# A change to a kernel

A Trainium2 kernel in raw Bass. Each change is traced through the code before it is run; then its result is given, and at the end why.

## The inputs

From the reference program:

~~~python
D_MODEL = 1024
BATCH = 1
SEQ = 256
DEPTH = 1
MIX_WIDTH = D_MODEL
MLSTM_WIDTH = MIX_WIDTH // 2
MLSTM_HEADS = 4
MLSTM_HEAD_DIM = MLSTM_WIDTH // MLSTM_HEADS
MLSTM_CHUNK = 128
MLSTM_M_INIT = -1e30
HYENA_WIDTH = MIX_WIDTH - MLSTM_WIDTH
HYENA_GROUPS = 4
HYENA_GROUP_DIM = HYENA_WIDTH // HYENA_GROUPS
HYENA_ORDER = 2
HYENA_DIRS = 2
HYENA_BANDS = 16
HYENA_EMB_DIM = 1 + 2 * HYENA_BANDS
HYENA_FILTER_HIDDEN = 64
HYENA_WINDOW_SHIFT = 0.05
HYENA_SLOW_DECAY = -math.log(1e-2) / 1.5
HYENA_FAST_DECAY = -math.log(1e-2) / 0.3
SHORT_CONV = 3
N_GATE_COLS = 4 * MLSTM_HEADS
PROJ_COLS = 4 * MLSTM_WIDTH + N_GATE_COLS + (HYENA_ORDER + 1) * HYENA_WIDTH
N_EXPERTS = 16
EC_CAPACITY_FACTOR = 2
EXPERT_FF = 2 * D_MODEL
RMS_EPS = 1e-6
DEPTH_2 = 2
CTX_LEN = 256
GRID_W = 64
HEAD_DIM = 64
NA_HEADS = 6
NA_WIN_ROWS = 8
NA_WIN_COLS = 16
GLA_HEADS = 4
GLA_DK = 32
GLA_DV = 64
GLA_RANK = 16
GLA_GATE_NORM = 16.0
GLA_CHUNK = 64
GQA_Q_HEADS = 6
GQA_KV_HEADS = 2
Q_BLOCK = 128
def setup_inputs(seed=0):
    out = dict(first_inputs(seed))
    for name, value in second_inputs(seed + 1).items():
        if name != "x":
            out[name + "_2"] = value
    return out
def setup_inputs(seed=0):
    import zlib
    import numpy as np
    out = dict(_drawn_inputs(seed))
    spreads = {}
    factors = {'g_mix': 4.938,
     'conv_qk_b': 23.071,
     'mlstm_norm_g': 8.0,
     'hy_freq': 3.54,
     'hyena_norm_g': 5.263,
     'g_ffn': 3.836,
     'g_final': 3.102,
     'ctx_2': 4.089,
     'b_ada_2': 5.517,
     'na_rpb_2': 64.0,
     'gla_wa2_2': 6.03,
     'gla_ba_2': 57.158,
     'gla_norm_w_2': 8.0,
     'gqa_qnorm_w_2': 8.0,
     'gqa_knorm_w_2': 8.0}
    for name, (base, spread) in spreads.items():
        noise = np.random.default_rng([zlib.crc32(name.encode()), seed]).standard_normal(out[name].shape)
        drawn = base * np.exp(spread * noise) if base else spread * noise
        out[name] = jnp.asarray(drawn.astype(out[name].dtype))
    for name, factor in factors.items():
        out[name] = (out[name] * factor).astype(out[name].dtype)
    return out
~~~

## The kernel

This version passes the check below. Parts that the changes do not touch are left out, as marked.

~~~python
from contextlib import ExitStack
import concourse.bass as bass
from concourse import mybir
import numpy as np
ALU = mybir.AluOpType
ACT = mybir.ActivationFunctionType
AX = mybir.AxisListType
F32 = mybir.dt.float32
P = 128
D = 1024
KD = D // P
T = 256
TT = T // P
W = 512
# ... lines 15 to 34 left out
def offsets(parts):
    at, out = 0, {}
    for name, width in parts:
        out[name] = (at, at + width)
        at += width
    return out, at
TABLES1 = [("ident", 128), ("ones", 128), ("tri_f", 128), ("tri_b", 128), ("neg_f", 128), ("neg_b", 128),
           ("before", 128), ("slots", CAP), ("dft_c", 512), ("dft_s", 512), ("dft_n", 256), ("idft_c", 512),
# ... lines 43 to 48 stand in the diff
    t = {}
# ... lines 50 to 92 left out
    for m in (32, 16, 8, 4, 2):
        a, b = np.arange(P)[:, None] % 32, np.arange(32)[None]
        lv.append((a // m == b // m) & (a // (m // 2) != b // (m // 2)))
# ... lines 96 to 102 stand in the diff
    bands = np.linspace(1e-4, 15, 16, dtype=np.float32)[None]
    z = np.concatenate([t, np.cos(bands * w), -np.sin(bands * w)], -1)
    return np.ascontiguousarray(z.T.astype(np.float32))
def build(nc, I, out):
    ctx = ExitStack()
    with ctx:
        def sb(name, shape):
            return ctx.enter_context(nc.sbuf_tensor(name, shape, F32))
        def sem(name):
            return ctx.enter_context(nc.semaphore(name))
# ... lines 113 to 118 stand in the diff
        XC = sb("XC", [P, KD, 2 * T])
        xT = XC[:, :, 0:T]
        arena = sb("arena", [P, 28700])
        def at(start, *shape):
            n = int(np.prod(shape))
            v = arena[:, start:start + n]
            if len(shape) == 2:
                v = v.rearrange("p (a b) -> p a b", b=shape[1])
            if len(shape) == 3:
                v = v.rearrange("p (a b c) -> p a b c", b=shape[1], c=shape[2])
            return v
        def pc(name, j=0, n=1):
            a = pcol[name][0] + j
            return par[:, a:a + n]
        def tb(name):
            return tab[:, slice(*tcol[name])]
# ... lines 135 to 146 left out
        hxp = at(9216, 12, T + 2)
# ... lines 148 to 155 left out
        hxc = at(18472, 12, T)
# ... lines 157 to 181 left out
        rmx = at(28128, TT)
# ... lines 183 to 189 stand in the diff
        diag = at(4096, NE, P)
# ... lines 191 to 199 left out
        ysb = at(18216, D)
# ... lines 201 to 206 stand in the diff
        A2, B2, AB_ = at(2272, 8, 2), at(2288, 8, 2), at(2312, 8)
        nm, sm = at(2304, 4), at(2308, 4)
        U = at(2400, KD, 2 * T)
        ex = at(2400, 2, 2 * T)
        hat = at(3424, 2, 2, T)
        AT = at(4448, 8, T)
        naq, nak, nav = at(6496, 3, 2 * T), at(8032, 3, 2 * T), at(9568, 4, 384)
        glq, glk, glv, glg = at(11104, 2 * T), at(11616, 2 * T), at(12128, 4, T), at(13152, 2, 2 * T)
        gllr, gaq, gav = at(14176, 2 * T), at(14688, 5, 2 * T), at(17248, 4, P)
        rtmp = gllr[:, 0:T]
# ... lines 217 to 222 stand in the diff
        sarg, khat, qe = at(27616, 4, T), at(27616, 2, T), at(28128, 2, T)
# ... lines 224 to 229 left out
        def open_bank(pe, name):
            n = len(place)
            assert name not in place, name
            b, use = place[name] = (n % NB, n // NB)
            if use:
                pe.wait_ge(free[b], use)
            return ps[b]
        def close_bank(ins, name):
            ins.then_inc(full[place[name][0]], 1)
        def read_bank(eng, name):
            b, use = place[name]
            eng.wait_ge(full[b], use + 1)
            return ps[b]
        def chain(eng, own):
            said = {}
            def count(s):
                said[s.name] = said.get(s.name, 0) + 1
                return said[s.name]
            def step(ins, sem=None, frees=None):
                if frees is not None:
                    b, use = place[frees]
                    sem, value = free[b], use + 1
                else:
                    sem = sem or own
                    value = count(sem)
                ins.then_inc(sem, 1)
                eng.wait_ge(sem, value)
            def tell(sem):
                count(sem)
                eng.sem_inc(sem, 1)
            return step, tell
        s_x = sem("x_loaded")
        s_load = sem("tables_loaded")
        s_fil = sem("filter_inputs_loaded")
# ... lines 264 to 270 stand in the diff
        ks_ready, kspec_ready = sem("filters_ready"), sem("filter_spectra_ready")
        sq_ready, root_ready, h_ready = sem("squares_ready"), sem("roots_ready"), sem("h_ready")
        qk_evac, hx_evac, o_evac = sem("qk_evacuated"), sem("hx_evacuated"), sem("o_gate_ready")
        v_ready = sem("v_ready")
        conv_ready, qk_ready = sem("qk_convolved"), sem("qk_ready")
        z_ready, zt_ready, y_ready = sem("z_ready"), sem("z_by_token_ready"), sem("y_spectrum_ready")
# ... lines 277 to 296 left out
        (s_tab2, s_ww, c_ready, c2_ready, u_ready, proj_ready, zb_ready, gsq_ready, groot_ready, gnorm_ready,
         rope_ready, abs_ready, log_ready, sarg_ready, sexp_ready, khat_ready, qe_ready, ktok_ready,
         lev_arg, lev_exp, lev_ready, lev_used, atc_ready, at_ready, og_ready,
# ... lines 300 to 306 stand in the diff
            return w.rearrange("(k p) n -> p k n", p=P)[:, a:a + n, :]
        w_ada, w_in, w_out = I["w_ada"][0], I["w_in"][0], I["w_out"][0]
# ... lines 309 to 316 stand in the diff
# ... lines 317 to 340 left out
        STREAMS = [[0, 1], [0]]
        RUNS = [[0, 1], [2]]
        LEVELS = [256, 128, 64, 32, 16, 8, 4, 2, 1]
# ... lines 344 to 368 left out
        def pe_second(pe, take, release, release_with):
            mm, tr = nc.tensor.matmul, nc.tensor.transpose
            for l in range(2):
# ... lines 372 to 420 left out
                for t in range(4):
                    b = open_bank(pe, f"na_v{t}{L}")
# ... lines 423 to 437 stand in the diff
                    close_bank(mm(b[:, 0:T], tb2("rope_r"), gaq[:, c, 0:T], start=True, stop=True), f"rot{c}{L}")
# ... lines 439 to 450 left out
                for si, st in enumerate(STREAMS[l]):
                    run = RUNS[l][si]
# ... lines 453 to 456 left out
                    for n, m_ in enumerate(LEVELS):
                        if m_ > 1:
                            pe.wait_ge(lev_ready, 8 * run + n + 1)
# ... lines 460 to 483 left out
                        if m_ not in (64, 1):
                            m.then_inc(lev_used, 1)
                    if st == 0:
                        pe.wait_ge(qe_ready, l + 1)
                    for c in range(2):
                        b = open_bank(pe, f"go{c}{st}{L}")
                        if c == 0:
                            pe.wait_ge(at_ready, run + 1)
# ... lines 492 to 590 left out
        def _(pe):
# ... lines 592 to 599 left out
            def release(ins):
                ins.then_inc(drained, 1)
                freed.append((drained, 1 + sum(s is drained for s, _ in freed)))
# ... lines 603 to 635 left out
            pe.wait_ge(s_load, 32)
# ... lines 637 to 708 left out
            for t in range(TT):
                for d in range(2):
                    o = b[:, 8 * t + 4 * d:8 * t + 4 * d + 4]
                    whole = (t == 1) == (d == 0)
                    if whole:
# ... lines 714 to 720 stand in the diff
                for t in range(TT):
# ... lines 722 to 728 stand in the diff
# ... lines 729 to 734 left out
            for d in range(2):
                for t in range(TT):
                    for hp in range(2):
                        b = open_bank(pe, f"num{d}{t}{hp}")
                        ss = [s for s in range(TT) if (s <= t if d == 0 else s >= t)]
                        for i in range(2):
                            for s in ss:
# ... lines 742 to 748 stand in the diff
                for h in range(H):
                    m = nc.tensor.transpose(b[:, P * h:P * h + P], hs[:, H * t + h, :], ident)
# ... lines 751 to 763 stand in the diff
# ... lines 764 to 769 left out
                    if f == 0:
# ... lines 771 to 777 stand in the diff
                    for i in range(2):
                        for f in range(TT):
                            for r in range(2):
                                ch = P * (2 * c + i)
                                m = mm(b[:, T * i:T * i + T], Y[:, 2 * r + f, ch:ch + P], idft["cs"[r]][:, f, :],
# ... lines 783 to 789 stand in the diff
            pe.wait_ge(ym_ready, 1)
            pe.wait_ge(yh_ready, 1)
            for j in range(2):
                w = take(f"out{j}")
                for i in range(2):
# ... lines 795 to 800 stand in the diff
# ... lines 801 to 803 left out
            for t in range(TT):
                for half in range(2):
                    b = open_bank(pe, f"ht{t}{half}")
# ... lines 807 to 817 stand in the diff
# ... lines 818 to 876 left out
        def act_mixers(act, step, tell):
            def a(out_, in_, f, **kw):
# ... lines 879 to 886 stand in the diff
            act.wait_ge(s_load, 32)
# ... lines 888 to 924 left out
            for m in range(12):
# ... lines 926 to 928 left out
                step(a(hxp[:, m, 1:T + 1], b[:, T * i:T * i + T], ACT.Identity, bias=pc("b_hx", m)),
                     frees=name if i else None)
            tell(hx_evac)
# ... lines 932 to 949 stand in the diff
            step(a(rst, sst, ACT.Sqrt, scale=1.0 / P, bias=tb("eps")), ss_ready)
            ada2()
            for o in range(2):
                for t in range(TT):
                    name = f"zt{o}{t}"
# ... lines 955 to 973 stand in the diff
                    step(a(htok[:, t, 512 * half:512 * half + 512], b[:], ACT.Copy), frees=f"ht{t}{half}")
# ... lines 975 to 980 stand in the diff
                tell(xs_ready)
            for g2 in range(2):
                b = read_bank(act, f"ct{g2}")
                step(a(CT[:, 2 * g2:2 * g2 + 2, :], b[:].rearrange("p (a b) -> p a b", a=2), ACT.Copy), frees=f"ct{g2}")
                tell(ct_ready)
            with act.Fori(0, GROUPS) as i:
                def silu(u):
                    act.wait_ge(gate_done, i * UNITS + (u + 1))
                    a(sg[:, u % 2, :], ps[u % 2][:, 0:P], ACT.Silu).then_inc(sg_ready, 1)
                silu(0)
                for u in range(UNITS):
                    if u + 1 < UNITS:
                        silu(u + 1)
                    act.wait_ge(tr_done, i * UNITS + (u + 1))
                    a(hdT[:, u % 2, :], ps[4][:, 0:P], ACT.Copy).then_inc(hdt_ready, 1)
            root("ssf")
        def modulated(dve, step, tell, gain, scale, shift, k, src):
            v = nc.vector
# ... lines 999 to 1004 stand in the diff
            for j in range(KD):
                step(stt(out=hT[:, j, :], in0=src[:, j, :], scalar=A1[:, j:j + 1], in1=rs, op0=ALU.mult, op1=ALU.mult))
                step(ts(hT[:, j, :], hT[:, j, :], shift[:, j:j + 1], None, ALU.add))
            tell(h_ready)
        def dve_mixers(dve, step, tell):
            v = nc.vector
            tt, ts, stt = v.tensor_tensor, v.tensor_scalar, v.scalar_tensor_tensor
# ... lines 1012 to 1019 left out
            ada1, ada2 = (ada_steps(tiles, lambda name, j: None, turned) for tiles in (ADA1, ADA2))
            dve.wait_ge(s_load, 32)
# ... lines 1022 to 1066 left out
            modulated(dve, step, tell, pc("g_mix", 0, 8), mod[:, 8:16], mod[:, 0:8], 1, xT)
            dve.wait_ge(s_row, 64)
            step(v.memset(vtok, 1.0))
# ... lines 1070 to 1075 stand in the diff
                    step(stt(out=dst, in0=src[:, j:j + T], scalar=pc(wname, n * j + m), in1=dst, op0=ALU.mult, op1=ALU.add))
# ... lines 1077 to 1091 left out
            step(stt(out=ab, in0=fi, scalar=-1.0, in1=fi, op0=ALU.mult, op1=ALU.max))
# ... lines 1093 to 1108 stand in the diff
                    s8 = src[:, t].rearrange("p d h -> p (d h)")
# ... lines 1110 to 1112 left out
            for t in range(TT):
                for d in range(2):
# ... lines 1115 to 1117 left out
                        step(v.tensor_reduce(MF[:, 1 - t, d, :], b3, AX.X, ALU.max))
# ... lines 1119 to 1125 stand in the diff
            step(tt(EM, FI, MX, ALU.add), mx_ready)
            diagonals(MX)
            for t in range(TT):
                for d in range(2):
                    name = f"mrow{d}{t}"
                    b3 = read_bank(dve, name)[:].rearrange("p (h s) -> p h s", h=H)
                    for s in range(TT):
# ... lines 1133 to 1136 left out
                        last = s == (1 if (d == 1 or t == 1) else 0)
# ... lines 1138 to 1144 stand in the diff
                for d in range(2):
# ... lines 1146 to 1159 left out
            for d in range(2):
                for t in range(TT):
                    for hp in range(2):
# ... lines 1163 to 1169 left out
                        for i in range(2):
                            o = hs[:, H * t + 2 * hp + i, :]
                            fr = name if i else None
                            if d == 0:
# ... lines 1174 to 1185 stand in the diff
                    step(stt(out=yT[:, h, P * t:P * t + P], in0=b[:, P * h:P * h + P], scalar=pc("mlstm_norm_g", h),
                             in1=sgo[:, h, P * t:P * t + P], op0=ALU.mult, op1=ALU.mult), frees=f"ym{t}" if h == 3 else None)
            tell(ym_ready)
# ... lines 1189 to 1195 stand in the diff
                    kb = KB[:, o, :] if f == 0 else kr
                    step(tt(ta, kr, re[:], ALU.mult))
                    step(tt(tc, ki, im[:], ALU.mult))
                    step(tt(Y[:, f, :], ta, tc, ALU.subtract))
# ... lines 1200 to 1206 stand in the diff
                    for i in range(2):
                        g = 2 * c + i
                        z = hxc[:, 8 + g, :]
# ... lines 1210 to 1223 left out
            for j in range(4):
                b = read_bank(dve, f"mix{j}")
                for i in range(2):
# ... lines 1227 to 1236 stand in the diff
            step(tt(logit, logit, bc(rmx, 2, TT, NE), ALU.subtract), lg_max)
            dve.wait_ge(lg_exp, 1)
            step(v.tensor_reduce(rsm, logit, AX.X, ALU.add))
            step(v.reciprocal(rsm, rsm))
# ... lines 1241 to 1246 stand in the diff
                    R = read_bank(dve, name)[:].rearrange("p (e t) -> p e t", e=4)
                    for i in range(TT):
                        mine = bc(aff[:, i, 4 * g:4 * g + 4], 2, 4, P)
                        fr = name if i else None
                        if i == j:
                            step(tt(cmp2, R, mine, ALU.is_equal))
                            step(tt(cmp2, cmp2, bc(tb("before"), 1, 4, P), ALU.mult))
                        step(tt(cmp_, R, mine, ALU.is_ge if j < i else ALU.is_gt), frees=fr)
# ... lines 1255 to 1260 stand in the diff
                step(tt(selg[:, t], sel[:, t], bc(aff[:, t, :], 2, NE, CAP), ALU.mult))
# ... lines 1262 to 1266 left out
            with dve.Fori(0, GROUPS) as i:
                v.tensor_copy(xcur, xs[:, :, bass.ts(i, P)]).then_inc(xcur_ready, 1)
# ... lines 1269 to 1273 left out
                for n in range(2):
                    v.tensor_copy(ysb[:, W * n:W * n + W], ps[5 + n][:]).then_inc(y_evac, 1)
# ... lines 1276 to 1291 left out
        def act_second(act, step, tell):
            a = nc.scalar.activation
            def evac(name, dst, f=ACT.Copy, n=None, width=P, **kw):
                b = read_bank(act, name)
                src = b[0:width, 0:n] if n else b[:]
                if len(dst.shape) == 3:
                    src = src.rearrange("p (a b) -> p a b", a=dst.shape[1])
                step(a(dst, src, f, **kw), frees=name)
# ... lines 1300 to 1308 left out
            for l in range(2):
                L = str(l)
                nq = (2 - l) * T
# ... lines 1312 to 1333 left out
                def square(c):
                    n = nq if c < 3 else 2 * T
                    step(a(gsq[:, c % 2, 0:n], gaq[:, c, 0:n], ACT.Square), gsq_ready)
# ... lines 1337 to 1349 stand in the diff
                act.wait_ge(sarg_ready, l + 1)
                step(a(sarg, sarg, ACT.Exp), sexp_ready)
                evac("kt" + L, ktok)
                tell(ktok_ready)
                for si, st in enumerate(STREAMS[l]):
                    run = RUNS[l][si]
                    for n in range(8):
                        act.wait_ge(lev_arg, 8 * run + n + 1)
                        step(a(ex[:, n % 2, :], ex[:, n % 2, :], ACT.Exp), lev_exp)
                    if run:
                        act.wait_ge(og_ready, run)
# ... lines 1361 to 1363 left out
                act.wait_ge(og_ready, RUNS[l][-1] + 1)
# ... lines 1365 to 1389 left out
                def norm_roots(r):
# ... lines 1391 to 1398 left out
                    if n < 3:
                        for k in range(KD):
                            act.wait_ge(xhat_ready, KD * n + k + 1)
# ... lines 1402 to 1409 left out
        def dve_second(dve, step, tell):
            v = nc.vector
            tt, ts, stt = v.tensor_tensor, v.tensor_scalar, v.scalar_tensor_tensor
            dve.wait_ge(s_x, 32)
            for l in range(2):
                L = str(l)
                nq = (2 - l) * T
                mod2 = mod2s[:, l]
                if l == 0:
                    for k in range(KD):
# ... lines 1420 to 1433 stand in the diff
                    x = gaq[:, c, 0:T]
                    step(tt(x, x, tb2("rope_c"), ALU.mult))
                    step(tt(x, x, rtmp, ALU.add))
# ... lines 1437 to 1457 left out
                for si, st in enumerate(STREAMS[l]):
                    run = RUNS[l][si]
                    b0, b1 = B[:, 0, T * st:T * st + T], B[:, 1, T * st:T * st + T]
                    def args(n):
                        m = LEVELS[n]
                        h = m // 2
                        c, d, ek, eq = (x.rearrange("p (n m) -> p n m", m=m) for x in (b0, b1, ex[:, n % 2, 0:T], ex[:, n % 2, T:2 * T]))
                        mid0, mid1 = (bc(x, 2, T // m, h) for x in (c[:, :, h - 1], d[:, :, h]))
                        step(tt(ek[:, :, 0:h], mid0, c[:, :, 0:h], ALU.subtract))
# ... lines 1467 to 1485 stand in the diff
                        lv = dgt[:, 0:384].rearrange("p (t x) -> p t x", t=2)
                        step(tt(lv, b[:, 0:384].rearrange("p (t x) -> p t x", t=2), bc(lvmask, 1, 2, 192), ALU.mult), frees=name)
# ... lines 1488 to 1498 stand in the diff
                        o = og[:, c, T * st:T * st + T]
                        step(v.tensor_copy(o, b[:, 0:T]), frees=f"go{c}{st}{L}")
# ... lines 1501 to 1583 left out
# ... lines 1584 to 1604 stand in the diff
                             (w3[0:64, :], I["hy_w3"][0]), (hhp[0:64, 0:3], I["hy_cols"]),
                             (dlt, I["hy_deltas"].to_broadcast([P, 4 * W]))):
                sp.dma_start(dst, src).then_inc(s_fil, 16)
            sp.dma_start(par[:], I["params"]).then_inc(s_load, 16)
            sp.dma_start(tab[:], I["tables1"]).then_inc(s_load, 16)
            sp.dma_start(xT, I["xT"].rearrange("(k p) t -> p k t", p=P)).then_inc(s_x, 16)
            def load(n):
                if n >= RING:
                    sp.wait_ge(*freed[n - RING])
                sp.dma_start(slot(n, stream[n][1]), stream[n][1]).then_inc(landed[n % RING], 16)
            for n in range(RING):
                load(n)
            sp.dma_start(bv, I["b_v"].to_broadcast([P, W])).then_inc(s_row, 16)
            sp.dma_start(bg, I["b_gates"].to_broadcast([P, NG])).then_inc(s_row, 16)
            sp.dma_start(wg, cols(w_in, 4 * W, NG)).then_inc(s_row, 16)
            sp.dma_start(wr, cols(I["w_router"][0], 0, NE)).then_inc(s_row, 16)
            for n in range(RING, n_before):
                load(n)
            def load_moe(m, i, ahead=0):
                v, s, _ = moe_slot(m)
                kind, u = moe[m - RING]
                before = (m < RING)
                if ahead or not before:
                    sp.wait_ge(moe_done[kind], i * UNITS + (u + 1))
                sp.dma_start(v, moe_source(*moe[m], i + ahead)).then_inc(s, 16)
            sp.dma_start(XC[:, :, T:2 * T], I["ctxT"].rearrange("(k p) t -> p k t", p=P)).then_inc(s_x, 16)
            for m in range(RING):
                sp.wait_ge(*freed[n_before - RING + m])
# ... lines 1633 to 1640 left out
            for n in range(n_before + GROUPS * len(moe), len(stream)):
                name, src = stream[n]
                if name == "na_q0":
# ... lines 1644 to 1649 stand in the diff
                        sp.wait_ge(o_ready, 1)
                    for half in range(2):
                        src_ = bass.AP(I["rpb"].tensor, (l * 42) * P, [[1, 64], [P, 42 - half], [1, 64]])
                        sp.dma_start(WW[64 * half:64 * half + 64, half:42, :], src_).then_inc(s_ww, 16)
                sp.wait_ge(*freed[n - RING])
                v = slot(n, src)
                if len(src.shape) == 4:
                    for h in range(2):
                        sp.dma_start(v[:, :, 256 * h:256 * h + 256], src[:, :, h, :]).then_inc(landed[n % RING], 16)
                else:
                    sp.dma_start(v, src).then_inc(landed[n % RING], 16)
            sp.wait_ge(out_ready, 1)
            sp.dma_start(out.rearrange("(k p) t -> p k t", p=P), xT).then_inc(s_out, 16)
            sp.wait_ge(s_out, 16)
_DIRECT = ["w_ada", "w_in", "w_out", "hy_w1", "hy_w2", "hy_w3", "hy_deltas", "w_router", "w_gate", "w_up", "w_down",
           "w_ada_2", "w_in_2", "w_out_2", "w_ffn_in_2", "w_ffn_out_2"]
def kernel_arrays(inputs):
# ... lines 1667 to 1672 left out
    one = {"c": i["c"], "b_qk": b_in[0:1024], "b_o": b_in[1536:2048], "b_hx": b_in[2064:3600]}
# ... lines 1674 to 1677 left out
    for l in range(2):
        for n, _ in COLS2:
# ... lines 1680 to 1686 stand in the diff
    a["b_gates"] = np.ascontiguousarray(b_in[None, 2048:2064])
    rpb = np.asarray(i["na_rpb_2"])[:, :, 4:11, :].reshape(2, 42, 31)
# ... lines 1689 to 1706 left out
~~~

## The check

Each version is built for the chip and then run in the instruction-level simulator with its race detector on. The run must end, and the outputs must be finite and agree with the reference within bounds. A version can fail by a data race, a semaphore race, a deadlock, NaN or inf, wrong values, a read of memory that it has not written, or a refusal by the build. The simulator fills memory that was never written with NaN and refuses most reads of bytes that still belong to an earlier tile. The race detector takes semaphore waits and drains, with what follows from them, as order. Queue order serves between TensorE's matmuls and transposes, except in the row-tile case below; on another engine it does not order a compute instruction's write after an earlier compute instruction's read, whatever the distance. It also counts as data races, when nothing orders them, two engines on one PSUM bank and 32-partition quadrant, reads included; two matmuls from different row tiles of one tiling mode into one bank and quadrant; and two Pool instructions in which different Q7 cores both read or both write the same 16 partitions, the cores being counted from each operand's start partition. A wait on an engine's compute instruction covers its earlier compute instructions. Most reads of SBUF or PSUM bytes last written under another tensor's name are refused, padding included.

## Change 1, to the kernel above

~~~diff
--- before.py
+++ after.py
@@ -43,6 +43,7 @@
            ("idft_s", 512), ("minus_t", 2), ("eps", 1), ("ln_eps", 1), ("keep_im", 1), ("swap_im", 1), ("pick", 2)]
 TABLES2 = [("half64", 128), ("flip64", 128), ("neg_col", 64), ("rope_c", 256), ("rope_s", 256),
            ("rope_r", 128), ("gla_lv", 160), ("diag32", 32), ("gla_bd", 256)]
+TABLES3 = [("halves", 32), ("spread", 4 * 128)]
 def tables():
     f8 = np.float64
     i = np.arange(P)
@@ -96,7 +97,9 @@
     t["gla_lv"] = np.concatenate(lv, 1)
     t["gla_bd"] = (i[:, None] // 32 == np.arange(T)[None] // 64)
     t["diag32"] = 2.0 * (np.arange(P)[:, None] % 32 == np.arange(32)[None])
-    return [np.concatenate([t[n].astype(np.float32).reshape(P, w) for n, w in ts], 1) for ts in (TABLES1, TABLES2)]
+    t["halves"] = (i[:, None] // 64 == np.arange(32)[None] // 16)
+    t["spread"] = (i[:, None, None] == 32 * np.arange(4)[:, None] + 16 * (i // 64))
+    return [np.concatenate([t[n].astype(np.float32).reshape(P, w) for n, w in ts], 1) for ts in (TABLES1, TABLES2, TABLES3)]
 def features():
     t = np.linspace(0.0, 1.0, T, dtype=np.float32)[:, None]
     w = (2.0 * np.pi * np.arange(T, dtype=np.float32)[:, None] / T).astype(np.float32)
@@ -113,6 +116,7 @@
         pcol, n_cols = offsets(COLS)
         tcol, n_tab = offsets(TABLES1)
         tcol2, n_tab2 = offsets(TABLES2)
+        n_tab3 = offsets(TABLES3)[1]
         ring = sb("ring", [P, RING, SLOT])
         par = sb("par", [P, n_cols])
         tab = sb("tab", [P, n_tab])
@@ -183,7 +187,7 @@
         rsm = at(28130, TT)
         mod2early = at(28132, 2, 48, 2)
         cpad = at(28324, KD, 32)
-        stages = {"ada": at(9216, 2, W), "ada0_": at(14376, 2, W), "ada1_": at(14376, 2, W)}
+        stages = {"ada": at(9216, 2, W), "ada0_": at(14376, 2, W), "ada1_": at(12312, 2, W)}
         sel = at(0, TT, NE, CAP)
         selg = at(1024, TT, NE, CAP)
         htok = at(2048, TT, D)
@@ -201,6 +205,8 @@
         T2 = at(23600, 8 * T)
         def tb2(name):
             return arena[:, slice(*tcol2[name])]
+        halves = tab[:, 2 * P:2 * P + 32]
+        spread = tab[:, 2 * P + 32:2 * P + 32 + 4 * P].rearrange("p (j m) -> p j m", m=P)
         lvmask = arena[:, tcol2["gla_lv"][0]:tcol2["diag32"][1]]
         wa2 = at(1664, 4, P).rearrange("p (l d) x -> p l d x", l=2)
         mod2s = at(1408, 2, 48, 2)
@@ -217,6 +223,7 @@
         HID = at(6496, 22, 2 * T)
         oT = at(17760, KD, 2 * T)
         gsq, S0, grt, ktok = at(17760, 2, 2 * T), at(18784, 2, T), at(20320, 2, 2 * T), at(21344, 4, P)
+        grow = at(20320, 5, P)
         WW = at(21856, 42, 64)
         la, B, og, AB2 = at(24544, 2, 2 * T), at(25568, 2, 2 * T), at(26592, 2, 2 * T), at(26592, 2, 2 * T)
         dgt = at(24544, 448)
@@ -264,7 +271,8 @@
         s_row = sem("rows_loaded")
         landed = [sem(f"landed{i}") for i in range(RING)]
         drained = sem("slots_drained")
-        act_own, dve_own = sem("act_step"), sem("dve_step")
+        act_own, dve_own, pool_own = sem("act_step"), sem("dve_step"), sem("pool_step")
+        pad_ready, gsq_used, gsqrt_ready = sem("pads_ready"), sem("gqa_squares_used"), sem("gqa_square_roots")
         hid_ready, hid2_ready = sem("hid_ready"), sem("hid2_ready")
         arg_ready = sem("sine_argument_ready")
         win_ready, win_used = sem("window_ready"), sem("window_used")
@@ -300,7 +308,7 @@
          osq_ready, oroot_ready, nm_ready, pe_ready, pn_ready, pt_ready, o_ready, res_ready,
          mu_ready, cen_ready, csq_ready, lroot_ready, sga_ready, hj_ready, hid2_done, out_ready, s_out) = map(sem, names.split())
         x3_ready, row_ready = sem("x_first_block"), sem("modulation_row_ready")
-        xhat_ready = sem("normed_by_tile")
+        xhat_ready, hc_ready = sem("normed_by_tile"), sem("hyena_convolved")
         def cols(w, a, n):
             return w.rearrange("(k p) n -> p k n", p=P)[:, :, a:a + n]
         def rows(w, a, n):
@@ -309,8 +317,9 @@
         stream = [(f"ada{j}", cols(w_ada, 512 * j, 512)) for j in range(12)]
         stream += [(n, cols(w_in, a, 512)) for n, a in (("q", 0), ("k", 512), ("v", 1024), ("o", 1536),
                                                         ("x1", 2064), ("x2", 2576), ("z", 3088))]
-        stream += [(f"ada{l}_{j}", cols(I["w_ada_2"][l], 512 * j, 512)) for l in range(2) for j in range(12)]
+        stream += [(f"ada0_{j}", cols(I["w_ada_2"][0], 512 * j, 512)) for j in range(12)]
         stream += [(f"out{j}", cols(w_out, 512 * j, 512)) for j in range(2)]
+        stream += [(f"ada1_{j}", cols(I["w_ada_2"][1], 512 * j, 512)) for j in range(12)]
         n_before = len(stream)
         UNITS = 16
         GROUPS = NE // 4
@@ -423,15 +432,27 @@
                     close_bank(tm("na_v", w, 0, 384, t, b, 0), f"na_v{t}{L}")
                 release_with(f"na_v3{L}")
                 pe.wait_ge(proj_ready, l + 1)
-                pe.wait_ge(s_tab2, 32)
+                pe.wait_ge(s_tab2, 48)
                 for d in range(2):
                     b = open_bank(pe, f"z{d}{L}")
                     close_bank(mm(b[:], wa2[0:32, l, d, :], gllr[0:32, :], start=True, stop=True), f"z{d}{L}")
+                for q, chunks in enumerate(((0, 1, 2), (3, 4))):
+                    nj = nq // P if q == 0 else 4
+                    b = open_bank(pe, f"gn{q}{L}")
+                    for i, c in enumerate(chunks):
+                        pe.wait_ge(gsq_ready, 5 * l + c + 1)
+                        for j in range(nj):
+                            m = mm(b[32 * j:32 * j + 32, P * i:P * i + P], halves, gsq[:, c % 2, P * j:P * j + P], start=True, stop=True)
+                        if c < 2:
+                            m.then_inc(gsq_used, 1)
+                    close_bank(m, f"gn{q}{L}")
                 for c in range(5):
-                    n = nq if c < 3 else 2 * T
-                    pe.wait_ge(gsq_ready, 5 * l + c + 1)
-                    b = open_bank(pe, f"gn{c}{L}")
-                    close_bank(mm(b[:, 0:n], tb2("half64"), gsq[:, c % 2, 0:n], start=True, stop=True), f"gn{c}{L}")
+                    nj = nq // P if c < 3 else 4
+                    pe.wait_ge(groot_ready, 2 * l + (1 if c < 3 else 2))
+                    b = open_bank(pe, f"gb{c}{L}")
+                    for j in range(nj):
+                        m = mm(b[:, P * j:P * j + P], spread[0:32 * nj, j, :], grow[0:32 * nj, c, :], start=True, stop=True)
+                    close_bank(m, f"gb{c}{L}")
                 for c in range(5):
                     pe.wait_ge(gnorm_ready, 5 * l + c + 1)
                     b = open_bank(pe, f"rot{c}{L}")
@@ -714,7 +735,6 @@
                         mm(o, ones, LF[:, 1 - t, d, :], start=True, stop=False)
                     m = mm(o, tri[d], LF[:, t, d, :], start=not whole, stop=True)
             close_bank(m, "F")
-            ada2()
             dg = T1.rearrange("p (t d x) -> p t d x", t=TT, d=2)
             for r, name in ((1, "arow"), (2, "mrow")):
                 pe.wait_ge(diag_ready, r)
@@ -722,7 +742,7 @@
                     for d in range(2):
                         b = open_bank(pe, f"{name}{d}{t}")
                         close_bank(mm(b[:], ones, dg[:, t, d, :], start=True, stop=True), f"{name}{d}{t}")
-                ada2(2)
+                ada2()
             pe.wait_ge(qk_ready, 1)
             for h in range(H):
                 b = open_bank(pe, f"s{h}")
@@ -742,7 +762,7 @@
                                 m = mm(b[:, 129 * i:129 * i + 129], E[:, H * (2 * d + s) + 2 * hp + i, P * t:P * t + P],
                                        vtok[:, s, 2 * hp + i, :], start=(s == ss[0]), stop=(s == ss[-1]))
                         close_bank(m, f"num{d}{t}{hp}")
-                        ada2()
+                    ada2()
             pe.wait_ge(hn_ready, 1)
             for t in range(TT):
                 b = open_bank(pe, f"ym{t}")
@@ -751,13 +771,13 @@
                 close_bank(m, f"ym{t}")
             ada2()
             for o in range(2):
-                pe.wait_ge(z_ready, o + 1)
+                pe.wait_ge(z_ready if o else hc_ready, 1)
                 for t in range(TT):
                     b = open_bank(pe, f"zt{o}{t}")
                     for g in range(4):
                         m = nc.tensor.transpose(b[:, P * g:P * g + P], hxc[:, 8 + g, P * t:P * t + P], ident)
                     close_bank(m, f"zt{o}{t}")
-                ada2(2)
+                ada2()
                 pe.wait_ge(zt_ready, 2 * (o + 1))
                 for f in range(TT):
                     b = open_bank(pe, f"ure{o}{f}")
@@ -771,7 +791,6 @@
                         for s in range(TT):
                             m = mm(b[:], dft["n"][:, s, :], ztok[:, s, :], start=False, stop=(s == 1))
                     close_bank(m, f"uim{o}{f}")
-                    ada2()
                 pe.wait_ge(y_ready, o + 1)
                 for c in range(2):
                     b = open_bank(pe, f"y{o}{c}")
@@ -783,7 +802,7 @@
                                        start=(f == 0 and r == 0), stop=(f == 1 and r == 1))
                     close_bank(m, f"y{o}{c}")
                 ada2()
-            pe.wait_ge(z_ready, 4)
+            pe.wait_ge(z_ready, 3)
             for c in range(2):
                 b = open_bank(pe, f"hss{c}")
                 close_bank(mm(b[:], ones, T1[:, 512 * c:512 * c + 512], start=True, stop=True), f"hss{c}")
@@ -795,6 +814,7 @@
                     fmajor(f"mix{2 * j + i}", w, 2 * i, yT)
                 release_with(f"mix{2 * j + 1}")
             sums("ss1", T1v, 2)
+            ada2(3)
             pe.wait_ge(h_ready, 2)
             b = open_bank(pe, "logit")
             for t in range(TT):
@@ -807,11 +827,13 @@
                     for k in range(4):
                         m = nc.tensor.transpose(b[:, P * k:P * k + P], hT[:, 4 * half + k, P * t:P * t + P], ident)
                     close_bank(m, f"ht{t}{half}")
+            ada2(2)
             for t in range(TT):
                 pe.wait_ge(aff_ready, t + 1)
                 for g in range(4):
                     b = open_bank(pe, f"aff{t}{g}")
                     close_bank(mm(b[:], ones, diags[t][:, 4 * g:4 * g + 4, :], start=True, stop=True), f"aff{t}{g}")
+                    ada2()
             pe.wait_ge(ht_ready, 4)
             pe.wait_ge(sel_ready, 1)
             for k in range(KD):
@@ -879,8 +901,8 @@
                 return nc.scalar.activation(out_, in_, f, **kw)
             def a_rows(name, j):
                 b = read_bank(act, f"row_{name}{j}")
-                if j >= 2 or name == "ada1_":
-                    read_bank(act, f"col_{name}{j - 2}" if j >= 2 else f"col_ada0_{j + 10}")
+                if j >= 2:
+                    read_bank(act, f"col_{name}{j - 2}")
                 step(a(stages[name][:, j % 2, :], b[:], ACT.Copy), frees=f"row_{name}{j}")
                 tell(row_ready)
             ada1, ada2 = (ada_steps(tiles, a_rows, lambda name, j: None) for tiles in (ADA1, ADA2))
@@ -932,18 +954,17 @@
             act.wait_ge(g_ready, 1)
             step(a(LG, AB, ACT.Exp, scale=-1.0))
             step(a(LG, LG, ACT.Ln, bias=1.0), g_ln)
-            ada2()
             act.wait_ge(conv_ready, 1)
             step(a(qkT, qkT, ACT.Silu), qk_ready)
-            ada2(2)
+            ada2()
             act.wait_ge(mx_ready, 1)
             step(a(EM, EM, ACT.Exp, scale=-1.0), em_ready)
-            ada2(2)
+            ada2()
             act.wait_ge(e_arg, 1)
             for g in range(4):
                 lo, hi = ((0, T), (P, T), (0, P), (0, T))[g]
                 step(a(E[:, H * g:H * g + H, lo:hi], E[:, H * g:H * g + H, lo:hi], ACT.Exp, scale=-1.0), e_ready)
-            ada2(9)
+            ada2(5)
             act.wait_ge(hs_ready, 1)
             for j in range(8):
                 step(a(T1[:, P * j:P * j + P], hs[:, j, :], ACT.Square, accum_out=sst[:, j:j + 1]))
@@ -955,19 +976,21 @@
                     b = read_bank(act, name)
                     step(a(ztok[:, t, :], b[:], ACT.Copy), frees=name)
                     tell(zt_ready)
-                ada2(5)
+                ada2(2)
             for c in range(2):
                 name = f"hss{c}"
                 b = read_bank(act, name)
                 step(a(T1[:, 1024 + 512 * c:1536 + 512 * c], b[:], ACT.Sqrt, scale=1.0 / P, bias=tb("eps")), frees=name)
             tell(root_ready)
-        def act_moe(act, step, tell):
+            return ada2
+        def act_moe(act, step, tell, ada2):
             a = nc.scalar.activation
             def root(name):
                 b = read_bank(act, name)
                 step(a(rs, b[:, 0:T], ACT.Sqrt, scale=1.0 / D, bias=tb("eps")), frees=name)
                 tell(root_ready)
             root("ss1")
+            ada2(3)
             for t in range(TT):
                 for half in range(2):
                     b = read_bank(act, f"ht{t}{half}")
@@ -975,6 +998,7 @@
                     tell(ht_ready)
             act.wait_ge(lg_max, 1)
             step(a(logit, logit, ACT.Exp), lg_exp)
+            ada2(10)
             for k in range(KD):
                 b = read_bank(act, f"xs{k}")
                 step(a(xs[:, k, :], b[:], ACT.Copy), frees=f"xs{k}")
@@ -999,6 +1023,8 @@
             tt, ts, stt = v.tensor_tensor, v.tensor_scalar, v.scalar_tensor_tensor
             T1v = T1.rearrange("p (a b) -> p a b", b=T)
             step(tt(T1v, src, src, ALU.mult), sq_ready)
+            if k == 3:
+                read_bank(dve, "col_ada0_11")
             step(stt(out=A1, in0=scale, scalar=1.0, in1=gain, op0=ALU.add, op1=ALU.mult))
             dve.wait_ge(root_ready, k)
             step(v.reciprocal(rs, rs))
@@ -1070,6 +1096,7 @@
             for pad in (qkp, hxp):
                 for e in (0, T + 1):
                     step(v.memset(pad[:, :, e:e + 1], 0.0))
+            tell(pad_ready)
             def conv(dst, src, wname, bname, m, n):
                 step(ts(dst, src[:, 0:T], pc(wname, m), pc(bname, m), ALU.mult, ALU.add))
                 for j in (1, 2):
@@ -1093,16 +1120,11 @@
             tell(g_ready)
             dve.wait_ge(g_ln, 1)
             step(stt(out=LF, in0=FI, scalar=0.0, in1=LG, op0=ALU.min, op1=ALU.subtract), lf_ready)
-            dve.wait_ge(hx_evac, 1)
-            for m in range(12):
-                conv(hxc[:, m, :], hxp[:, m, :], "conv_hy_w", "conv_hy_b", m, 12)
-            tell(z_ready)
             b = read_bank(dve, "F")
             F4 = b[:, 0:16].rearrange("p (t d h) -> p t d h", t=TT, d=2)
             for t in range(TT):
                 step(tt(AC[:, t], Gv[:, t, :, 0, :], F4[:, t], ALU.subtract))
             step(v.tensor_copy(FI, F4), frees="F")
-            ada2()
             def diagonals(src):
                 for t in range(TT):
                     d8 = T1[:, 1024 * t:1024 * t + 1024].rearrange("p (j x) -> p j x", j=8)
@@ -1119,7 +1141,7 @@
                     e3 = E[:, 0:H, 0:P]
                     step(tt(e3, b3, bc(neg[d], 1, H, P), ALU.add), frees=name)
                     step(v.tensor_reduce(MD[:, t, d, :], e3, AX.X, ALU.max))
-            ada2(2)
+            ada2()
             step(v.tensor_copy(MX, MD))
             step(tt(MX[:, 1, 0, :], MX[:, 1, 0, :], MF[:, 1, 0, :], ALU.max))
             step(tt(MX[:, 0, 1, :], MX[:, 0, 1, :], MF[:, 0, 1, :], ALU.max))
@@ -1138,7 +1160,7 @@
                         step(tt(e3, b3, bc(AC[:, s, d, :], 2, H, P), ALU.subtract), frees=name if last else None)
                         if s == t:
                             step(ts(e3, e3, 0.0, None, ALU.max))
-            ada2(2)
+            ada2()
             tell(e_arg)
             dve.wait_ge(e_ready, 4)
             for t in range(TT):
@@ -1174,12 +1196,13 @@
                                 step(ts(o, b3[:, i, 0:P], dn[:, i:i + 1], None, ALU.mult), frees=fr)
                             else:
                                 step(stt(out=o, in0=b3[:, i, 0:P], scalar=dn[:, i:i + 1], in1=o, op0=ALU.mult, op1=ALU.add), frees=fr)
-                        ada2()
+                    ada2()
             tell(hs_ready)
             dve.wait_ge(ss_ready, 1)
             step(v.reciprocal(rst, rst))
             step(tt(hs, hs, bc(rst, 2, 8, P), ALU.mult), hn_ready)
             dve.wait_ge(o_evac, 1)
+            dve.wait_ge(hc_ready, 1)
             for t in range(TT):
                 b = read_bank(dve, f"ym{t}")
                 for h in range(H):
@@ -1189,7 +1212,7 @@
             ada2()
             ta, tc = T1[:, 0:W], T1[:, W:2 * W]
             for o in range(2):
-                ada2(2)
+                ada2()
                 for f in range(TT):
                     re, im = read_bank(dve, f"ure{o}{f}"), read_bank(dve, f"uim{o}{f}")
                     kr, ki = KR[:, 2 * o + f, :], KI[:, 2 * o + f, :]
@@ -1200,7 +1223,6 @@
                     step(tt(ta, kb, im[:], ALU.mult), frees=f"uim{o}{f}")
                     step(tt(tc, ki, re[:], ALU.mult), frees=f"ure{o}{f}")
                     step(tt(Y[:, 2 + f, :], ta, tc, ALU.add))
-                    ada2()
                 tell(y_ready)
                 for c in range(2):
                     b = read_bank(dve, f"y{o}{c}")
@@ -1227,10 +1249,12 @@
                     m = 2 * j + i
                     step(stt(out=xT[:, m, :], in0=b[:, T * i:T * i + T], scalar=mod[:, 16 + m:17 + m], in1=xT[:, m, :],
                              op0=ALU.mult, op1=ALU.add), frees=f"mix{j}" if i else None)
-        def dve_moe(dve, step, tell):
+            return ada2
+        def dve_moe(dve, step, tell, ada2):
             v = nc.vector
             tt, ts, stt = v.tensor_tensor, v.tensor_scalar, v.scalar_tensor_tensor
             modulated(dve, step, tell, pc("g_ffn", 0, 8), mod[:, 32:40], mod[:, 24:32], 3, xT)
+            ada2(3)
             b = read_bank(dve, "logit")
             step(v.tensor_copy(logit, b[:, 0:2 * NE].rearrange("p (t e) -> p t e", t=TT)), frees="logit")
             step(v.tensor_reduce(rmx, logit, AX.X, ALU.max))
@@ -1241,6 +1265,7 @@
             step(tt(aff, logit, bc(rsm, 2, TT, NE), ALU.mult))
             for t in range(TT):
                 step(tt(diags[t], bc(ident, 1, NE, P), bc(aff[:, t, :], 2, NE, P), ALU.mult), aff_ready)
+            ada2(2)
             for j in range(TT):
                 for g in range(4):
                     name = f"aff{j}{g}"
@@ -1255,6 +1280,7 @@
                         if i == j:
                             step(tt(cmp_, cmp_, cmp2, ALU.add))
                         step(v.tensor_reduce(rpart[:, j, i, 4 * g:4 * g + 4], cmp_, AX.X, ALU.add))
+                    ada2()
             step(tt(rank, rpart[:, 0], rpart[:, 1], ALU.add))
             for t in range(TT):
                 step(tt(sel[:, t], bc(rank[:, t, :], 2, NE, CAP), bc(tb("slots"), 1, NE, CAP), ALU.is_equal))
@@ -1337,13 +1363,18 @@
                 square(0)
                 square(1)
                 for c in range(5):
-                    n = nq if c < 3 else 2 * T
-                    if c >= 2:
-                        act.wait_ge(gnorm_ready, 5 * l + c - 1)
-                    evac(f"gn{c}{L}", grt[:, c % 2, 0:n], ACT.Sqrt, n=n, scale=1 / 64, bias=tb("eps"))
-                    tell(groot_ready)
-                    if c + 2 < 5:
+                    if c < 2:
+                        act.wait_ge(gsq_used, 2 * l + c + 1)
                         square(c + 2)
+                    if c == 2:
+                        read_bank(act, "gn0" + L)
+                        square(4)
+                for q, (c, n) in enumerate(((0, 3), (3, 2))):
+                    np_ = 32 * (nq // P) if q == 0 else P
+                    b = read_bank(act, f"gn{q}{L}")
+                    step(a(grow[0:np_, c:c + n, :], b[0:np_, 0:P * n].rearrange("p (c t) -> p c t", c=n), ACT.Sqrt,
+                           scale=1 / 64, bias=tb("eps")[0:np_]), frees=f"gn{q}{L}")
+                    tell(gsqrt_ready)
                 act.wait_ge(abs_ready, l + 1)
                 step(a(AB2, AB2, ACT.Exp, scale=-1.0))
                 step(a(AB2, AB2, ACT.Ln, bias=1.0), log_ready)
@@ -1420,14 +1451,18 @@
                         dve.wait_ge(u_ready, k + 1)
                         step(ts(XC[:, k, :], XC[:, k, :], ALPHA, None, ALU.mult))
                 dve.wait_ge(zb_ready, l + 1)
-                dve.wait_ge(s_tab2, 32)
+                dve.wait_ge(s_tab2, 48)
                 step(stt(out=AB2, in0=la, scalar=-1.0, in1=la, op0=ALU.mult, op1=ALU.max), abs_ready)
+                for q, (c, n) in enumerate(((0, 3), (3, 2))):
+                    np_ = 32 * (nq // P) if q == 0 else P
+                    dve.wait_ge(gsqrt_ready, 2 * l + q + 1)
+                    step(v.reciprocal(grow[0:np_, c:c + n, :], grow[0:np_, c:c + n, :]), groot_ready)
                 for c in range(5):
                     n = nq if c < 3 else 2 * T
-                    dve.wait_ge(groot_ready, 5 * l + c + 1)
-                    step(v.reciprocal(grt[:, c % 2, 0:n], grt[:, c % 2, 0:n]))
+                    b = read_bank(dve, f"gb{c}{L}")
                     w = pc(("qnorm_" if c < 3 else "knorm_") + L)
-                    step(stt(out=gaq[:, c, 0:n], in0=gaq[:, c, 0:n], scalar=w, in1=grt[:, c % 2, 0:n], op0=ALU.mult, op1=ALU.mult), gnorm_ready)
+                    step(stt(out=gaq[:, c, 0:n], in0=gaq[:, c, 0:n], scalar=w, in1=b[:, 0:n], op0=ALU.mult, op1=ALU.mult), frees=f"gb{c}{L}")
+                    tell(gnorm_ready)
                 for c in range(5):
                     b = read_bank(dve, f"rot{c}{L}")
                     step(tt(rtmp, b[:, 0:T], tb2("rope_s"), ALU.mult), frees=f"rot{c}{L}")
@@ -1467,19 +1502,10 @@
                         step(tt(ek[:, :, h:m], mid1, d[:, :, h:m], ALU.subtract))
                         step(tt(eq[:, :, 0:h], d[:, :, 0:h], mid1, ALU.subtract))
                         step(tt(eq[:, :, h:m], c[:, :, h:m], mid0, ALU.subtract), lev_arg)
-                    args(0)
                     for n in range(8):
-                        if n + 1 < 8:
-                            args(n + 1)
-                        dve.wait_ge(lev_exp, 8 * run + n + 1)
                         if n >= 2:
-                            if LEVELS[n - 2] == 64:
-                                read_bank(dve, f"ga3{st}{L}")
-                            else:
-                                dve.wait_ge(lev_used, 7 * run + n - 1 - (n - 2 > 2))
-                        e2 = ex[:, n % 2, :].rearrange("p (a b) -> p a b", a=2)
-                        step(tt(hat[:, n % 2, 0, :], e2[:, 0, :], glk[:, T * st:T * st + T], ALU.mult))
-                        step(tt(hat[:, n % 2, 1, :], e2[:, 1, :], glq[:, T * st:T * st + T], ALU.mult), lev_ready)
+                            dve.wait_ge(lev_ready, 8 * run + n - 1)
+                        args(n)
                     for h in range(4):
                         name = f"gd{h}{st}{L}"
                         b = read_bank(dve, name)
@@ -1488,11 +1514,10 @@
                         lr = dgt[:, 384:448].rearrange("p (t x) -> p t x", t=2)
                         step(v.tensor_reduce(lr, lv.rearrange("p t (v x) -> p t x v", v=6), AX.X, ALU.add))
                         dve.wait_ge(atc_ready, 4 * run + h + 1)
-                        for t in range(2):
-                            for j in range(4):
-                                q = slice(32 * j, 32 * j + 32)
-                                c = P * t + 32 * j
-                                step(v.tensor_copy(AT[q, 2 * h + t, c:c + 32], lr[q, t, :]))
+                        for j in range(4):
+                            q = slice(32 * j, 32 * j + 32)
+                            both = at(4448 + 2 * T * h + 32 * j, 2, T + P)[q, :, 0:32]
+                            step(v.tensor_copy(both, lr[q]))
                     tell(at_ready)
                     for c in range(2):
                         b = read_bank(dve, f"go{c}{st}{L}")
@@ -1584,21 +1609,48 @@
                 residual("fo", 40)
                 layer_norm(1)
             tell(out_ready)
+        def pool_mixers(pool, step, tell):
+            g = nc.gpsimd
+            pool.wait_ge(s_load, 32)
+            pool.wait_ge(pad_ready, 1)
+            pool.wait_ge(conv_ready, 1)
+            pool.wait_ge(hx_evac, 1)
+            for m in range(12):
+                x, y, tmp = hxc[:, m, :], hxp[:, m, :], at(12312, T)
+                step(g.tensor_scalar(x, y[:, 0:T], pc("conv_hy_w", m), pc("conv_hy_b", m), ALU.mult, ALU.add))
+                for j in (1, 2):
+                    step(g.tensor_scalar(tmp, y[:, j:j + T], pc("conv_hy_w", 12 * j + m), None, ALU.mult))
+                    step(g.tensor_tensor(x, x, tmp, ALU.add))
+            tell(hc_ready)
+        def pool_second(pool, step, tell):
+            tt = nc.gpsimd.tensor_tensor
+            for l in range(2):
+                for si, st in enumerate(STREAMS[l]):
+                    run = RUNS[l][si]
+                    for n in range(8):
+                        pool.wait_ge(lev_exp, 8 * run + n + 1)
+                        if n >= 2:
+                            if LEVELS[n - 2] == 64:
+                                read_bank(pool, f"ga3{st}{l}")
+                            else:
+                                pool.wait_ge(lev_used, 7 * run + n - 1 - (n - 2 > 2))
+                        step(tt(hat[:, n % 2, 0, :], ex[:, n % 2, 0:T], glk[:, T * st:T * st + T], ALU.mult))
+                        step(tt(hat[:, n % 2, 1, :], ex[:, n % 2, T:2 * T], glq[:, T * st:T * st + T], ALU.mult), lev_ready)
         @block.scalar
         def _(act):
             step, tell = chain(act, act_own)
-            act_mixers(act, step, tell)
-            act_moe(act, step, tell)
+            act_moe(act, step, tell, act_mixers(act, step, tell))
             act_second(act, step, tell)
         @block.vector
         def _(dve):
             step, tell = chain(dve, dve_own)
-            dve_mixers(dve, step, tell)
-            dve_moe(dve, step, tell)
+            dve_moe(dve, step, tell, dve_mixers(dve, step, tell))
             dve_second(dve, step, tell)
         @block.gpsimd
         def _(pool):
-            pool.wait_ge(out_ready, 1)
+            step, tell = chain(pool, pool_own)
+            pool_mixers(pool, step, tell)
+            pool_second(pool, step, tell)
         @block.sync
         def _(sp):
             for dst, src in ((hw1[0:33, :], I["hy_w1"][0]), (hw2[0:64, :], I["hy_w2"][0]), (hfe[0:33, :], I["features"]),
@@ -1644,6 +1696,7 @@
                     sp.wait_ge(x3_ready, KD)
                     sp.dma_start(arena[:, 0:n_tab2], I["tables2"]).then_inc(s_tab2, 16)
                     sp.dma_start(wa2[0:32], I["gla_wa2"]).then_inc(s_tab2, 16)
+                    sp.dma_start(tab[:, 2 * P:2 * P + n_tab3], I["tables3"]).then_inc(s_tab2, 16)
                 if name in ("na_q0", "gl_qkv1"):
                     l = int(name[-1])
                     if l:
@@ -1680,7 +1733,7 @@
             src, reps = two.get(n, (n + "_2", 1))
             parts.append(c(np.asarray(i[src])[l], reps))
     a["params"] = np.ascontiguousarray(np.concatenate(parts, 1))
-    a["tables1"], a["tables2"] = tables()
+    a["tables1"], a["tables2"], a["tables3"] = tables()
     a["features"] = features()
     a["hy_cols"] = np.ascontiguousarray(np.stack([np.asarray(i[n])[0] for n in ("hy_freq", "hy_b1", "hy_b2")], 1))
     a["b_v"] = np.ascontiguousarray(b_in[None, 1024:1536])
~~~

### Trace

1. Hunks in order.
- TABLES3, `halves`, `spread`: new input of 32 + 512 = 544 columns, loaded into `tab[:, 256:800]`.
- `stages["ada1_"]` moves from 14376 to 12312.
- `grow` at 20320, 5×128.
- New semaphores: `pool_own`, `pad_ready`, `gsq_used`, `gsqrt_ready`, `hc_ready`.
- Stream: the ada1_ tiles now follow out0 and out1.
- PE second block: `gn0`/`gn1` compact sums, `gb{c}` spreads, and `s_tab2` 48.
- PE, ACT and DVE: `ada2` counts redistributed; part of them moves into the MoE front, and `ada2` is returned.
- `modulated` with k == 3 waits on `col_ada0_11`.
- Hyena convolution moves from DVE to Pool; `z_ready` counts drop by one.
- ACT/DVE norms: roots and reciprocals on `grow`.
- `hat` products move to Pool; `AT` copies are merged in pairs.

2. Table bytes. `tab` columns 0..255 are ident and ones. tri_f, tri_b, neg_f, neg_b and before occupy 256..895. The load writes 256..799, so ident, ones, slots and eps stay. Could a reader of `before` or `neg` still run? The load follows `sp.wait_ge(x3_ready, KD)`, after the MoE loop, while those readers sit in the mixers and the routing. Three DMAs give 48, and both printed waits are 48. Closed on the printed lines.

3. Table values. `halves[p,q]` is 1 when p//64 == q//16. `spread` broadcasts (128,1,1) with (4,128): 1 when p == 32j + 16(m//64). Output m of token block j picks row 32j for m < 64 and row 32j+16 otherwise, which holds that half's sum. All 32 rows of each group are written, so zero weights never meet NaN.

4. `gn` matmuls. For l=0, j is 0..3, outputs at partitions 0, 32, 64, 96, columns 128i; K=128, M=32. Does a later `start=True` destroy an earlier sum? The Trainium skill's PSUM page says first_mm clears bits, not data, and each group here is a single matmul. The tiles differ in column only, at a common row tile. For l=1, nq=256, so q=0 has nj=2, and ACT reads `b[0:64, 0:384]`. For q=1, nj=4 and 128 partitions. Every element read was written.

5. Square slots. Square 0 and 1 fill slots 0 and 1. Square 2 waits `gsq_used` 2l+1, square 3 waits 2l+2, and square 4 waits for `gn0` full, closed on the last matmul of c=2, the prior user of slot 0. PE waits `gsq_ready` 5l+c+1. For l=1 the counts are 6..10 and `gsq_used` 3, 4. No cycle appears: PE needs squares 0 to 2 for gn0, and ACT waits for gn0 after issuing square 3.

6. Roots. ACT writes `grow`, then increments `gsqrt_ready` (2l+1, 2l+2). DVE waits and inverts in place; `groot_ready` gives the same counts. PE waits 2l+1 for c<3 and 2l+2 otherwise. `gb` writes 512 or 256 columns, and DVE reads exactly n of them. K is 32·nj = 128 or 64 from partition 0. `grow` ends at 20960, below `ktok` at 21344. DVE overwrites `gaq` only after gn, hence after the squares. Closed by `step(..., frees=f"gb{c}{L}")` followed by `tell(gnorm_ready)`.

7. AT pairs. Start 4448 + 512h + 32j, second item 384 further. The old target is 256(2h+t) + 128t + 32j = 512h + 384t + 32j. The two agree at h=0, j=0 and at h=3, j=3. The source `lr[q]` is [32,2,32], as is the target.

8. Pool `hat`. `lev_exp` 8·run+n+1 orders `ex`, and through ACT and DVE the q/k tiles. Reuse of `hat[n%2]`: n=2 waits `lev_used` 7run+1; n=4 follows level 64 and uses the ga3 bank; n=5 waits 7run+3 (levels 256, 128, 32); n=7 waits 7run+5. DVE `args(n)` waits `lev_ready` 8run+n-1, which is level n-2. Could the next run's args(0) overwrite `ex` while Pool reads level 6? DVE has read the `go` banks first, and PE reached those after waiting for `lev_ready` of level 7. The same chain covers `hat`. Only SBUF operands are used; `read_bank(pool, ...)` only waits.

9. Pool convolution. hxp is 9216..12312 (12×258); tmp is 12312..12568. Is tmp live elsewhere? The Pool waits `conv_ready`; qkp, eight padded rows of 258, would fill 12312..14376, and that wait suits it, though its placement is left out. Pads come through `pad_ready`, data through `hx_evac`, parameters through `s_load` 32. Every Pool operation is followed by its own semaphore wait, and all operands start at partition 0, so the Q7 shares coincide. `tensor_scalar` and `tensor_tensor` on SBUF are GpSimd work.

10. Readers of hxc. PE waits `hc_ready` for o=0. DVE waits it before writing yT and thus before the y loop. With one earlier increment gone, o=1 waits `z_ready` 1 and the end waits 3. DVE may now write E, MD or T1 while Pool convolves; the declarations of E and yT are left out, so any overlap with hxp cannot be tested.

11. ada2 counts. Printed ACT calls before the change: 1+2+2+9+1+10 = 25. After: 1+1+5+1+4 = 12, then 3+10 = 13, again 25. PE before: 1+4+8+1+10 = 24; after: 2+4+1+4 = 11, then 3+2+8 = 13, total 24. Does the PE shortfall of one matter? The passing version has the same difference of one, so one PE call lies in omitted lines; with it PE takes 12 tiles before out0, matching the stream of 12 ada0_ tiles. DVE prints 1+2+2+8+1+8 = 22 before and 1+1+4+1+2 = 9, then 13, equally 22 after; omitted calls remain unchanged. 25 steps for 24 tiles fits a column step trailing its row by one, which also explains `col_ada0_11` inside the MoE front.

12. Deadlock in the new positions. ACT's seventh step needs PE's seventh, issued in the `num` loops after `e_ready`. In the MoE front ACT does root, then 3; PE does ss1, then 3; DVE's wait for `col_ada0_11` needs only row 11, copied before. PE's second tile after `ht` may wait for ACT's block of 10, which needs `lg_max`; DVE gives that without those tiles. The aff loops then alternate 8 and 8. No cycle on the printed lines.

13. Stages. ada1_ no longer shares 14376, so dropping the `col_ada0_{j+10}` wait is sound. Its first write follows ada1_0, taken after out0 and out1, hence after `hc_ready`, so Pool's tmp is dead. MoE tenants of 12312..13336 are partly left out.

14. Weighing. No fault was found on the printed lines. The riskiest new access is Pool's read of hxp and write of tmp beside DVE's mLSTM work; it is closed by `pool.wait_ge(conv_ready, 1)` and by `dve.wait_ge(hc_ready, 1)` ahead of yT. The remaining doubt is a race with a buffer whose address is left out. The forecast is a pass.

Verdict before the run: it passes the check (chance of passing: 73 in 100).

### Result

The version passed the check.

## Why change 1 passed

A near version was refused by the build:

~~~text
AssertionError: I-2969: 2 semaphore updates (gqa_squares_used, full1) on one instruction; bass accepts 1. The compiler would reject full1. Put full1 on a later instruction.
  line 611, in build: @block.tensor
  line 898, in _: pe_second(pe, take, release, release_with)
  line 448, in pe_second: close_bank(m, f"gn{q}{L}")
  line 245, in close_bank: ins.then_inc(full[place[name][0]], 1)
~~~

From that version to this one:

~~~diff
--- before.py
+++ after.py
@@ -444,5 +444,5 @@
                         for j in range(nj):
                             m = mm(b[32 * j:32 * j + 32, P * i:P * i + P], halves, gsq[:, c % 2, P * j:P * j + P], start=True, stop=True)
-                        if c < 4:
+                        if c < 2:
                             m.then_inc(gsq_used, 1)
                     close_bank(m, f"gn{q}{L}")
@@ -1364,7 +1364,10 @@
                 square(1)
                 for c in range(5):
-                    if c + 2 < 5:
-                        act.wait_ge(gsq_used, 4 * l + c + 1)
+                    if c < 2:
+                        act.wait_ge(gsq_used, 2 * l + c + 1)
                         square(c + 2)
+                    if c == 2:
+                        read_bank(act, "gn0" + L)
+                        square(4)
                 for q, (c, n) in enumerate(((0, 3), (3, 2))):
                     np_ = 32 * (nq // P) if q == 0 else P
~~~

The place most easily broken is the reuse of the two `gsq` slots, because the matmul that signals a slot free can also be the one that closes a bank. In `for q, chunks in enumerate(((0, 1, 2), (3, 4)))`, chunk 2 ends the first bank, and `close_bank(m, f"gn{q}{L}")` already puts a `full` increment on its last matmul.

The near version had `if c < 4: m.then_inc(gsq_used, 1)`, so at c=2 that matmul carried `gqa_squares_used` and then `full1`. The build refused it at instruction I-2969; the rule that bass accepts one semaphore update on a matmul comes from that message.

This version has `if c < 2:`, so chunks 0 and 1 carry only `gsq_used`, while chunks 2 and 4 carry only `full`. The dropped signal at c=2 is replaced on ACT by `read_bank(act, "gn0" + L)` before `square(4)`: that bank's `full` rises on the last reader of slot 0. `square(2)` and `square(3)` wait for `2 * l + c + 1`, values 1, 2 and then 3, 4, matching two increments per layer. Without the replacement wait nothing printed orders `square(4)` after chunk 2's matmuls; that variant was not run.

On a chip. No chip run of this version is shown, and a pass in the simulator leaves that open.

The trace in hindsight. The forecast was right. Step 5 decided the near version's place: it traced the slots and found `square(4)` covered by the `gn0` bank. It did not test whether any matmul carries two semaphore updates, which the code closes with `if c < 2:`. Recounted: `gsq_used` 1 to 4, ada2 totals 24, 25 and 22 on the printed lines, `grow` ending at 20960. Step 11 guessed at an omitted PE call and a trailing column step; steps 9, 10 and 13 leaned on left-out placements. The pass settles, for the simulator, step 10's doubt about overlap with `hxp` and step 13's about later tenants of 12312..13336.

To carry over. When a change adds a slot-free signal to matmuls in a loop, check whether the last matmul of a group also receives the bank's `then_inc`; if so, the bank's own signal can serve as the slot's release, provided the writer waits on it.
